# A change to a kernel

A Trainium2 kernel in Tile. Each change is traced through the code before it is run; then its result is given, and at the end why.

## The inputs

From the reference program:

~~~python
D_MODEL = 1024
BATCH = 1
SEQ = 1024
DEPTH = 1
DEC_BATCH = 8
DEC_SEQ = 1
PAST_LEN = 2048
PAGE_SIZE = 128
MIX_WIDTH = 2 * D_MODEL
SSD_WIDTH = MIX_WIDTH // 2
SSD_HEAD_DIM = 64
SSD_HEADS = SSD_WIDTH // SSD_HEAD_DIM
SSD_GROUPS = 4
SSD_HEADS_PER_GROUP = SSD_HEADS // SSD_GROUPS
SSD_STATE = 128
SSD_CHUNK = 128
CONV_W = 4
CONV_DIM = SSD_WIDTH + 2 * SSD_GROUPS * SSD_STATE
ATT_WIDTH = MIX_WIDTH // 4
ATT_HEAD_DIM = 64
ATT_HEADS = ATT_WIDTH // ATT_HEAD_DIM
DILATED_PAIRS = ((128, 1), (512, 4), (2048, 16))
MAX_WINDOW = 2048
ATT_BLOCK = 128
ROPE_THETA = 500000.0
ROPE_DIM = ATT_HEAD_DIM // 4
MEM_LEN = 256
CROSS_WIDTH = MIX_WIDTH // 4
CROSS_HEADS = 4
CROSS_HEAD_DIM = CROSS_WIDTH // CROSS_HEADS
NORM_EPS = 1e-6
N_IN = 2 * SSD_WIDTH + 2 * SSD_GROUPS * SSD_STATE + SSD_HEADS + 4 * ATT_WIDTH + 2 * CROSS_WIDTH
kernel_name = 'hymba_ssd_dilated_swa_memxattn_step'
F32 = jnp.float32
~~~

The reference program's inputs, by name, type and shape:

~~~text
x_prompt: float32 [1, 1024, 1024]
x_sample: float32 [8, 1, 1024]
mem_prompt: float32 [1, 256, 1024]
cache_win_k: float32 [1, 8, 2048, 8, 64]
cache_win_v: float32 [1, 8, 2048, 8, 64]
cache_mem_k: float32 [1, 8, 256, 4, 128]
cache_mem_v: float32 [1, 8, 256, 4, 128]
state_conv: float32 [1, 8, 3, 2048]
state_ssm: float32 [1, 8, 16, 64, 128]
pos_sample: int32 [8, 1]
ln_g: float32 [1, 1024]
w_in: float32 [1, 1024, 6160]
conv_w: float32 [1, 4, 2048]
conv_b: float32 [1, 2048]
dt_bias: float32 [1, 16]
a_log: float32 [1, 16]
d_skip: float32 [1, 16]
ssd_norm_g: float32 [1, 1024]
mem_norm_g: float32 [1, 1024]
w_mem_kv: float32 [1, 1024, 1024]
w_out: float32 [1, 2048, 1024]
final_norm_g: float32 [1024]
~~~

## The kernel

This version passes the check below. Parts that the changes do not touch are left out, as marked.

~~~python
import math
from collections import deque
from contextlib import ExitStack
import numpy as np
import concourse.bass as bass
import concourse.tile as tile
from concourse import mybir
from concourse._compat import with_exitstack
F32 = mybir.dt.float32
F32R = mybir.dt.float32r
I32 = mybir.dt.int32
AF = mybir.ActivationFunctionType
ALU = mybir.AluOpType
AX = mybir.AxisListType
PSUM = bass.MemoryType.PSUM
DRAM = bass.MemoryType.DRAM
P = 128
D = 1024
S = 1024
NB = 8
NT = S // P
KT = D // P
TOK = S + NB
CH = TOK // 3
EPS = 1e-6
BIG = 1.0e30
HUGE = 3.0e38
C_Z, C_X, C_B, C_C, C_DT = 0, 1024, 2048, 2560, 3072
C_Q, C_K, C_V, C_GA, C_QC, C_GC = 3088, 3600, 4112, 4624, 5136, 5648
@with_exitstack
def hybrid_step(ctx: ExitStack, tc: tile.TileContext, i, o):
    nc = tc.nc
    PE, ACT, DVE, POOL, SP = nc.tensor, nc.scalar, nc.vector, nc.gpsimd, nc.sync
    const = ctx.enter_context(tc.tile_pool(name="const", bufs=1))
    dram = ctx.enter_context(tc.tile_pool(name="dram", bufs=1, space=DRAM))
    phase = {}
    def psum_phase(name, **bufs):
        if phase:
            phase["guard"].__exit__(None, None, None)
        phase["guard"] = tc.tile_pool(name="psum" + name, bufs=1, space=PSUM, reuse_waits="tile")
        phase["pool"], phase["bufs"] = phase["guard"].__enter__(), bufs
    def bank(tag, name):
        return phase["pool"].tile([P, 512], F32, tag=tag, name=name, bufs=phase["bufs"][tag])
    psum_phase("A", acc=2, sc=2, tp=2, o=2)
    def load(name, shape, dt=F32, src=None, pool=const):
        t = pool.tile(shape, dt, tag=name, name=name)
        late(SP.dma_start(t, i[name] if src is None else src))
        return t
    hold = []
    def late(ins):
        if hold:
            after(hold[0], ins)
    def as32(ap):
        return ap.bitcast(F32)
    def split(h, l, src, hi=ACT, lo=POOL, mid=None):
        if hi is ACT:
            ACT.copy(h, src)
        else:
            hi.tensor_copy(h, src)
        lo.tensor_tensor(l, src, as32(h), op=ALU.subtract)
    ident = const.tile([P, P], F32, tag="ident", name="ident")
    identr = const.tile([P, P], F32R, tag="identr", name="identr")
    nhalf = const.tile([P, 1], F32, tag="nhalf", name="nhalf")
    POOL.memset(nhalf, -0.5)
    def rstd(out, ss, n, scale, eps):
        POOL.tensor_scalar(out, ss, scale, eps, op0=ALU.mult, op1=ALU.add)
        POOL.tensor_tensor(out, out, nhalf[:n], op=ALU.pow)
    guards = {}
    def open_pool(name, side="left"):
        guards[name] = tc.tile_pool(name=name, bufs=1, side=side, reuse_waits="tile")
        return guards[name].__enter__()
    def close_pool(*names):
        for name in names:
            guards.pop(name).__exit__(None, None, None)
# ... lines 75 to 77 left out
    def add(name, prepare, work, bar=False):
        fill.append([name, prepare, work, None, bar])
    def spend(ns):
        now[0] += ns
        for b in list(background):
            if now[0] >= b[0]:
                wait = next(b[1], None)
                if wait is None:
                    background.remove(b)
                else:
                    b[0] = now[0] + wait
    def ahead(most=2):
        for n, x in enumerate(list(fill)[:most]):
            if x[3] is None and not (n and fill[0][4] and fill[0][0] != "weights"):
                x[3] = (x[1](),)
    def step():
        while item or fill:
            if not item:
                ahead()
                x = fill.popleft()
                item.append((x[0], x[2](*x[3])))
            ns = next(item[0][1], None)
            if ns is not None:
                spend(ns)
                return ns
            finished.add(item.pop()[0])
        return 0
    def until(name):
        while name not in finished:
            if not step():
                assert name in finished, name
    def drain():
        while step():
            pass
    def drive(main, ratio):
        owed = 0.0
        for ns in main:
            owed += -ns if ns < 0 else ns * ratio
            if ns > 0:
                spend(ns)
            while owed > 0:
                ns = step()
                if not ns:
                    owed = 0.0
                owed -= ns
    def later(ns, work):
        background.append([now[0] + ns, work])
    def settle():
        while background:
            b = min(background)
            now[0] = max(now[0], b[0])
            spend(0)
    def product():
        return next(x for x in reversed(nc.cur_bb.bb.instructions) if x.engine == mybir.EngineType.PE)
    def after(product, ins):
        sync = mybir.DependencyInfo(mybir.DependencyClass.Sync, mybir.DependencyReason.DATA)
        tc.add_manual_dep(ins.ins, product.name, sync, reason="pace")
    small = ctx.enter_context(tc.tile_pool(name="small", bufs=1))
    sm_ = lambda shape, tag: small.tile(shape, F32, tag=tag, name=tag)
# ... lines 137 to 139 left out
    cat_d = dram.tile([2, NT, P, 8, P], F32, tag="cat_d", name="cat_d")
    z_d = dram.tile([8, P, S], F32, tag="z_d", name="z_d")
    w2_ = open_pool("w2", "right")
    hp_ = open_pool("hpool", "right")
    hTh = hp_.tile([P, KT, TOK], F32R, tag="hTh", name="hTh")
    hTl = hp_.tile([P, KT, TOK], F32R, tag="hTl", name="hTl")
# ... lines 146 to 149 left out
    def wpiece(name, src, n, start=None):
        if name in ("k3", "v2", "v3"):
            raw = xp_.tile([P, D], F32, tag="x", name="raw_" + name, bufs=2).rearrange("p (k n) -> p k n", k=2)
        elif name in ("q2", "q3"):
            raw = xp_.tile([P, 4, 512], F32, tag="mth" if name == "q2" else "mtl", name="raw_" + name)[:, :2]
        else:
            raw = wp_.tile([P, 2, 512], F32, tag="raw", name="raw_" + name, bufs=2)
# ... lines 157 to 160 left out
        h = wp_.tile([P, 2, 512], F32R, tag="wh", name="wh_" + name, bufs=5)
        l = wp_.tile([P, 2, 512], F32R, tag="wl", name="wl_" + name, bufs=5)
        split(h[:, :, :n], l[:, :, :n], raw[:, :, :n], lo=DVE)
        return h, l
    def wslot(name, cols, start=None, pieces=range(4)):
        out = []
        for j in pieces:
            off, src = 0, []
            for c0, n in cols:
                src.append((i["w_in"][256 * j:256 * j + 256, c0:c0 + n], off))
                off += n
            out.append(wpiece(f"{name}{j}", src, off, start))
        return out
    def tok_major(ps, slot, xh, xl, n=512, middle=None):
        for kt in range(KT):
            if kt == KT // 2 and middle:
                middle()
            wh, wl = (t[:, kt % 2, :n] for t in slot[kt // 2])
            PE.matmul(ps, lhsT=xh(kt), rhs=wh, start=(kt == 0), stop=False)
            PE.matmul(ps, lhsT=xh(kt), rhs=wl, start=False, stop=(kt == KT - 1 and not xl))
            if xl:
                PE.matmul(ps, lhsT=xl(kt), rhs=wh, start=False, stop=(kt == KT - 1))
            spend(640.0 if xl else 427.0)
    low = [DVE]
    def fslot(name, c0, n=P, w=None, start=None):
        raw = w2_.tile([P, KT, P], F32, tag="fraw", name="raw_" + name, bufs=2)[:, :, :n]
        load = SP.dma_start(raw, (i["w_in"] if w is None else w)[:, c0:c0 + n].rearrange("(k p) n -> p k n", p=P))
        if start:
            after(start, load)
        h = w2_.tile([P, KT, P], F32R, tag="fwh", name="wh_" + name, bufs=2)[:, :, :n]
        l = w2_.tile([P, KT, P], F32R, tag="fwl", name="wl_" + name, bufs=2)[:, :, :n]
        split(h, l, raw, lo=low[0])
        return h, l
    q_d = dram.tile([S, 512], F32, tag="q_d", name="q_d")
    def gain(name, pool):
        t = pool.tile([P, D], F32, tag="gain", name=name)
        SP.dma_start(t, i[name].unsqueeze(0).to_broadcast([P, D]))
        return t
    def norm_T(pool, name, src, n, g, dh, dl):
        x = pool.tile([P, D], F32, tag="x", name="x_" + name, bufs=2)[:n]
        SP.dma_start(x, src)
        sq = pool.tile([P, D], F32, tag="xsq", name="xsq_" + name)[:n]
        ss = pool.tile([P, 1], F32, tag="ss", name="ss_" + name, bufs=2)[:n]
        ACT.activation(sq, x, AF.Square, accum_out=ss)
        rs = pool.tile([P, 1], F32, tag="rs", name="rs_" + name, bufs=2)[:n]
# ... lines 206 to 216 left out
    def gain_of(name):
        def get():
            if name not in gains:
                gains[name] = gain(name, xp_)
            return gains[name]
        return get
    norms = {}
    def norm_start(T):
        if T in range(NT + 1):
            cs = slice(T * P, T * P + P) if T < NT else slice(S, TOK)
            src = i["x_prompt"][cs] if T < NT else i["x_sample"]
            high, low = (hTh[:, :, cs], hTl[:, :, cs]) if T < NT else (hTs[:, :, :NB], hTs[:, :, NB:])
            norms[T] = norm_T(xp_, f"{T}", src, cs.stop - cs.start, gain_of("ln_g"), high, low)
        elif T in ("m0", "m1"):
            ms = slice(int(T[1]) * P, int(T[1]) * P + P)
            norms[T] = norm_T(xp_, T, i["mem_prompt"][ms], P, gain_of("mem_norm_g"), mth[:, :, ms], mtl[:, :, ms])
        if T in norms:
            next(norms[T])
    def norm_end(T):
        for _ in norms.pop(T, ()):
            pass
    hTs = xc_.tile([P, KT, 2 * NB], F32R, tag="hTs", name="hTs")
# ... lines 239 to 246 left out
    def rope(out, x, n, c, s, eng):
        t = xp_.tile([P, 4, 8, 8], F32, tag="ropet", name="ropet")[:n]
        cb, sb = (v.unsqueeze(1).to_broadcast([n, 8, 8]) for v in (c, s))
        x1, x2 = x[:, :, 0:8], x[:, :, 8:16]
        eng.tensor_tensor(t[:, 0], x1, cb, op=ALU.mult)
        eng.tensor_tensor(t[:, 1], x2, sb, op=ALU.mult)
        eng.tensor_tensor(t[:, 2], x2, cb, op=ALU.mult)
        eng.tensor_tensor(t[:, 3], x1, sb, op=ALU.mult)
        eng.tensor_tensor(out[:, :, 0:8], t[:, 0], t[:, 1], op=ALU.subtract)
        eng.tensor_tensor(out[:, :, 8:16], t[:, 2], t[:, 3], op=ALU.add)
    def feature_tile(name, c0, done, m=P):
        def work(wh, wl):
            for c in range(3):
                ps = bank("acc", f"{name}_{c}")[:m, :CH]
                cs = slice(c * CH, (c + 1) * CH)
                for kt in range(KT):
                    PE.matmul(ps, lhsT=wh[:, kt], rhs=hTh[:, kt, cs], start=(kt == 0), stop=False)
                    PE.matmul(ps, lhsT=wl[:, kt], rhs=hTh[:, kt, cs], start=False, stop=False)
                    PE.matmul(ps, lhsT=wh[:, kt], rhs=hTl[:, kt, cs], start=False, stop=(kt == KT - 1))
                    if kt == KT - 1:
                        done(ps, c, cs)
                    yield 437.0
        add(name, lambda: fslot(name, c0, m), lambda slot: work(*slot))
    def gate(acc, key, kt, gs, name):
        def done(ps, c, cs):
            t = gp_.tile([P, CH], F32, tag="gt", name=f"gt_{name}{c}", bufs=2)
            g = gp_.tile([P, CH], F32, tag="gg", name=f"gg_{name}{c}", bufs=3)
            ACT.activation(t, ps, AF.Tanh, scale=0.5)
            DVE.scalar_tensor_tensor(g, t, 1.0, ps, op0=ALU.add, op1=ALU.mult)
            n = min(cs.stop, S) - cs.start
            assert key in finished, key
            a = acc[kt % 4]
            v = a[:, cs.start:cs.start + n]
            POOL.tensor_tensor(v, v, g[:, :n], op=ALU.mult)
            if n < CH:
                POOL.tensor_scalar(gs, g[:, n:], 0.5, None, op0=ALU.mult)
                SP.dma_start(cat_d[0, :, :, kt].rearrange("t p n -> p t n"), a.rearrange("p (t n) -> p t n", n=P))
        return done
    def z_tile(f):
        zs_ = []
        def done(ps, c, cs):
            if c == 0:
                zs_.append(gp_.tile([P, S], F32, tag="z", name=f"z{f}"))
            z = zs_[0]
            t = gp_.tile([P, CH], F32, tag="gt", name=f"tz{f}{c}", bufs=2)
            ACT.activation(t, ps, AF.Tanh, scale=0.5)
            n = min(cs.stop, S) - cs.start
            DVE.scalar_tensor_tensor(z[:, cs.start:cs.start + n], t[:, :n], 1.0, ps[:, :n], op0=ALU.add, op1=ALU.mult)
            if n < CH:
                DVE.scalar_tensor_tensor(zs[:, f], t[:, n:], 1.0, ps[:, n:], op0=ALU.add, op1=ALU.mult)
                SP.dma_start(z_d[f], z)
        feature_tile(f"z{f}", C_Z + P * f, done)
    def sample_attention(b_, name, H, sets, q_rows, rows_k, rows_v, scale, new, out):
        hd, R = 512 // H, NB * H
        t_ = lambda shape, tag, bufs=1: b_.tile(shape, F32, tag=tag, name=tag + name, bufs=bufs)
        wide = lambda tag, bufs: b_.tile([P, 512], F32, tag=tag, name=tag + name, bufs=bufs)
# ... lines 303 to 313 left out
        W = sets * P + (NB if new else 0)
# ... lines 315 to 348 left out
        tp = bank("tp", f"sP{name}")
# ... lines 350 to 362 left out
        def load_v(n):
            if n < len(order):
                g, s_, c = order[n]
                tiles[n] = wide("kt", 5)
                SP.dma_start(tiles[n], rows_v(4 * g + c, s_))
# ... lines 368 to 389 left out
    CS = 128 ** -0.5
# ... lines 391 to 393 left out
    def sample_cross(b_):
        qc_d = dram.tile([NB, 512], F32, tag="qc_d", name="qc_d")
        tp = bank("tp", "qcT")
        for c in range(4):
            PE.transpose(tp[:NB, c * P:(c + 1) * P], qcs[:, c], ident)
        qcr = b_.tile([NB, 512], F32, tag="qcr", name="qcr")
        DVE.tensor_copy(qcr, tp[:NB])
        SP.dma_start(qc_d, qcr)
        mem = lambda a: lambda b, s_: a[b, s_ * P:(s_ + 1) * P]
        yield from sample_attention(b_, "m", 4, 2, qc_d, mem(ck), mem(cv), CS, None, oXs)
    def samples():
        yield from sample_attention(sa_, "w", 8, 3, qs_d, win(wk), win(wv), 0.125, (o["win_k_s"], o["win_v_s"], 3.0), oAs)
        while "qc3" not in finished:
            yield 1000.0
        yield from sample_cross(sa_)
    qs_d = dram.tile([NB, 512], F32, tag="qs_d", name="qs_d")
    mth = xp_.tile([P, KT, 256], F32R, tag="mth", name="mth")
    mtl = xp_.tile([P, KT, 256], F32R, tag="mtl", name="mtl")
    def join(out, ps, low):
        DVE.tensor_copy(out[:2 * NB], ps[:2 * NB])
        SP.dma_start(low, out[NB:2 * NB])
        DVE.tensor_tensor(out[:NB], out[:NB], low, op=ALU.add)
    def token_tile(name, T, out, row, middle=None):
# ... lines 417 to 419 left out
        t = xp_.tile([P, 512], F32, tag="qkv", name=f"{name}sb{T}", bufs=2)
# ... lines 421 to 423 left out
        else:
            tok_major(ps[:2 * NB], slot, lambda kt: hTs[:, kt], None)
            join(t, ps, xp_.tile([P, D], F32, tag="xsq", name=f"{name}low")[:NB, :512])
# ... lines 427 to 433 left out
    def memory_tile(f, slot):
        wh, wl = slot
        ps = bank("acc", f"mem{f}")[:, :256]
        for kt in range(KT):
            PE.matmul(ps, lhsT=wh[:, kt], rhs=mth[:, kt], start=(kt == 0), stop=False)
            PE.matmul(ps, lhsT=wl[:, kt], rhs=mth[:, kt], start=False, stop=False)
            PE.matmul(ps, lhsT=wh[:, kt], rhs=mtl[:, kt], start=False, stop=(kt == KT - 1))
        t = xp_.tile([P, 512], F32, tag="qkv", name=f"mkv{f}", bufs=2)[:, :256]
        DVE.tensor_copy(t, ps)
        SP.dma_start(o["mem_k" if f < 4 else "mem_v"][:, f % 4], t)
        spend(2600.0)
    def next_norm(T):
        def middle():
            norm_start(T + 2)
            norm_end(T + 1)
            if T + 1 == NT:
                for k, t in enumerate((hTh, hTl)):
                    POOL.tensor_copy(t[:, :, S:], hTs[:, :, k * NB:(k + 1) * NB])
        return middle
# ... lines 453 to 456 left out
    posf = xc_.tile([NB, 1], F32, tag="posf", name="posf")
    DVE.tensor_copy(posf, pos)
    ang = xc_.tile([NB, 8], F32, tag="ang", name="ang")
    DVE.tensor_scalar(ang, inv, posf, None, op0=ALU.mult)
    turn = xc_.tile([NB, 8], F32, tag="turn", name="turn")
    turni = xc_.tile([NB, 8], I32, tag="turni", name="turni")
# ... lines 463 to 465 left out
    red = xc_.tile([NB, 8], F32, tag="red", name="red")
# ... lines 467 to 471 left out
    for sign in (1.0, -1.0):
        over = xc_.tile([NB, 8], F32, tag=f"over{sign}", name="over")
# ... lines 474 to 476 left out
    sin_s = xc_.tile([NB, 8], F32, tag="sin_s", name="sin_s")
    cos_s = xc_.tile([NB, 8], F32, tag="cos_s", name="cos_s")
    halfpi = xc_.tile([NB, 1], F32, tag="halfpi", name="halfpi")
    POOL.memset(halfpi, math.pi / 2)
    ACT.activation(sin_s, red, AF.Sin)
    neg = xc_.tile([NB, 8], F32, tag="neg", name="neg")
    DVE.tensor_scalar(neg, red, -1.0, None, op0=ALU.mult)
    DVE.tensor_tensor(neg, neg, red, op=ALU.max)
    ACT.activation(cos_s, neg, AF.Sin, scale=-1.0, bias=halfpi)
    xsr, dts, nega, dsk = sm_([P, 16, NB], "xsr"), sm_([NB, 16], "dts"), sm_([P, 16], "nega"), sm_([P, 8], "dsk")
    ng = load("ssd_norm_g", [P, 8], pool=small)
    cw, cb = load("conv_w", [P, 16, 4], pool=small), load("conv_b", [P, 16], pool=small)
    tri = load("tri", [P, P], pool=small)
    ones = sm_([P, P], "ones")
    for h in range(2):
        late(SP.dma_start(dsk[64 * h:64 * h + 64], i["d_skip"].rearrange("(t h) -> h t", h=2)[h].unsqueeze(0).to_broadcast([64, 8])))
    POOL.tensor_scalar(cw, cw, 0.5, None, op0=ALU.mult)
    POOL.tensor_scalar(cb, cb, 0.5, None, op0=ALU.mult)
    POOL.memset(ones, 1.0)
    sel = load("sel", [32, 16], pool=small)
    selr = small.tile([32, 16], F32R, tag="selr", name="selr")
    ACT.copy(selr, sel)
    dtb = sm_([P, 16], "dtb")
    late(SP.dma_start(dtb, i["dt_bias"].unsqueeze(0).to_broadcast([P, 16])))
    late(SP.dma_start(nega, i["a_log"].unsqueeze(0).to_broadcast([P, 16])))
    ACT.activation(nega, nega, AF.Exp)
    POOL.tensor_scalar(nega, nega, -1.0, None, op0=ALU.mult)
    for T in range(1, NT + 1):
        if T == NT:
            norm_start("m0")
        token_tile("q", T, q_d, qs_d, next_norm(T))
        if T == 3:
            hold[0] = start = product()
    later(0, samples())
    slot = wslot("k", [(C_K, 512)], start)
    for T in (0, NT, *range(1, NT)):
        token_tile("k", T, o["win_k"], o["win_k_s"])
        if T == 5:
            start = product()
        if T == 0:
            norm_start("m1")
        elif T in (2, 4):
            norm_end(f"m{T // 2 - 1}")
    slot = wslot("v", [(C_V, 512)])
    mem_w = [fslot("m0", 0, w=i["w_mem_kv"], start=start)]
    for T in (0, NT, *range(1, NT)):
        token_tile("v", T, o["win_v"], o["win_v_s"])
        if T < NT:
            if T < NT - 1:
                mem_w.append(fslot(f"m{T + 1}", P * (T + 1), w=i["w_mem_kv"], start=product()))
            memory_tile(T, mem_w.pop(0))
    hold.clear()
    close_pool("wpool", "xpool", "xcpool")
    gp_ = open_pool("gp")
    ca_ = open_pool("cacc")
    cp_ = open_pool("cpool")
    mkh = cp_.tile([P, 4, 256], F32R, tag="mkh", name="mkh")
    mkl = cp_.tile([P, 4, 256], F32R, tag="mkl", name="mkl")
    mvh = cp_.tile([P, 2, 4, P], F32R, tag="mvh", name="mvh")
    mvl = cp_.tile([P, 2, 4, P], F32R, tag="mvl", name="mvl")
    q_c, cacc = {}, {}
    def q_tile(c):
        def done(ps, n, cs):
            if n == 0:
                q_c[c] = [cp_.tile([P, S], F32R, tag=t, name=f"{t}{c}", bufs=3) for t in ("qch", "qcl")]
            qh, ql = q_c[c]
            e = min(cs.stop, S) - cs.start
            split(qh[:, cs.start:cs.start + e], ql[:, cs.start:cs.start + e], ps[:, :e], lo=DVE)
            if e < CH:
                DVE.tensor_copy(qcs[:, c], ps[:, e:])
        feature_tile(f"qc{c}", C_QC + P * c, done)
    def cross_attention():
        units = [(c, b, t) for c in range(4) for b in range(2) for t in range(2)]
        ps, pts, N = {}, {}, len(units)
        for n in range(N + 3):
            if n < N:
                c, b, t = units[n]
                until(f"qc{c}")
                qh, ql = q_c[c]
                sc = bank("sc", f"csc{n}")
                mx = cp_.tile([P, 3, 2], F32, tag="cmx", name=f"cmx{n}", bufs=4)
                p = ps[n] = cp_.tile([P, 2, 256], F32, tag="cp", name=f"cp{n}", bufs=3)
                for k in range(2):
                    T = 4 * b + 2 * t + k
                    v, cs = sc[:, 256 * k:256 * k + 256], slice(T * P, (T + 1) * P)
                    PE.matmul(v, lhsT=qh[:, cs], rhs=mkh[:, c], start=True, stop=False)
                    PE.matmul(v, lhsT=ql[:, cs], rhs=mkh[:, c], start=False, stop=False)
                    PE.matmul(v, lhsT=qh[:, cs], rhs=mkl[:, c], start=False, stop=True)
                DVE.tensor_reduce(mx[:, 0], sc.rearrange("p (k n) -> p k n", k=2), axis=AX.X, op=ALU.max)
                DVE.tensor_scalar(mx[:, 1], mx[:, 0], -CS, None, op0=ALU.mult)
                for k in range(2):
                    ACT.activation(p[:, k], sc[:, 256 * k:256 * k + 256], AF.Exp, scale=CS, bias=mx[:, 1, k:k + 1], accum_out=mx[:, 2, k:k + 1])
                DVE.reciprocal(mx[:, 2], mx[:, 2])
                for k in range(2):
                    DVE.tensor_scalar(p[:, k], p[:, k], mx[:, 2, k:k + 1], 0.5, op0=ALU.mult, op1=ALU.mult)
                yield 640.0
            if 2 <= n < N + 2:
                tp = bank("tp", f"cpT{n}").rearrange("p (m q) -> p m q", m=2)
                p = ps.pop(n - 2)
                for k in range(2):
                    for m in range(2):
                        PE.transpose(tp[:, m, k * P:(k + 1) * P], p[:, k, m * P:(m + 1) * P], ident)
                pts[n - 2] = [cp_.tile([P, 2, 256], F32R, tag=x, name=f"{x}{n}", bufs=2) for x in ("cpth", "cptl")]
                split(*pts[n - 2], tp, lo=DVE)
                yield 436.0
            if n >= 3:
                c, b, t = units[n - 3]
                if t == 0:
                    ob = bank("o", f"co{c}{b}")
                ph, pl = pts.pop(n - 3)
                v = ob[:, 256 * t:256 * t + 256]
                for m in range(2):
                    PE.matmul(v, lhsT=mvh[:, m, c], rhs=ph[:, m], start=(m == 0), stop=False)
                    PE.matmul(v, lhsT=mvl[:, m, c], rhs=ph[:, m], start=False, stop=False)
                    PE.matmul(v, lhsT=mvh[:, m, c], rhs=pl[:, m], start=False, stop=(m == 1))
                if t == 1:
                    if b == 0:
                        cacc[c] = ca_.tile([P, S], F32, tag="cacc", name=f"cacc{c}", bufs=4)
                    ACT.copy(cacc[c][:, 512 * b:512 * b + 512], ob)
                    if b == 1:
                        finished.add(f"cross{c}")
                yield 645.0
    for c in range(3):
        q_tile(c)
    for f in range(8):
        t = cp_.tile([P, 256], F32, tag="mkr", name=f"mkr{f}", bufs=2)
        SP.dma_start(t, o["mem_k" if f < 4 else "mem_v"][:, f % 4])
        if f < 4:
            split(mkh[:, f], mkl[:, f], t)
        else:
            if f == 4:
                until("qc1")
            tp = bank("tp", f"mvT{f}")
            for m in range(2):
                PE.transpose(tp[:, m * P:(m + 1) * P], t[:, m * P:(m + 1) * P], ident)
            for _ in range(3):
                step()
            split(mvh[:, :, f - 4], mvl[:, :, f - 4], tp[:, :256].rearrange("p (m d) -> p m d", m=2), lo=DVE)
    gates = lambda c: feature_tile(f"gc{c}", C_GC + P * c, gate(cacc, f"cross{c}", 4 + c, gsX[:, c], f"x{c}"))
    q_tile(3)
    z_tile(0)
    for c in range(4):
        gates(c)
    z_tile(1)
    until("qc2")
    drive(cross_attention(), 1.1)
    until("gc3")
    settle()
    close_pool("cpool", "cacc", "saw")
    psum_phase("B2", acc=2, sc=2, tp=2, o=2)
    ap_ = open_pool("apool")
    mask1, mask3 = load("mask1", [P, 256], pool=ap_), load("mask3", [P, P], pool=ap_)
    selw = load("selw", [16, 8, P], pool=ap_)
    ml_d = dram.tile([4, 96, P], F32, tag="ml_d", name="ml_d")
    aacc = {}
    kl, halves = [], [slice(64 * h, 64 * h + 64) for h in range(2)]
    for h in range(2):
        kl.append(ap_.tile([P, S], F32R, tag=f"kl{h}", name=f"kl{h}"))
        POOL.memset(as32(kl[h][halves[1 - h]]), 0.0)
    raw_qk, qk = {}, {}
    def load_qk(hp, c):
        hs = slice(hp * P, (hp + 1) * P)
        raw_qk[hp, c] = [ap_.tile([P, 4, 2, 64], F32, tag=t, name=f"{t}_{hp}{c}") for t in ("qt", "kt")]
        for t, src in zip(raw_qk[hp, c], (q_d, o["win_k"])):
            SP.dma_start(t, src[512 * c:512 * c + 512, hs].rearrange("(c p) (h d) -> p c h d", p=P, h=2))
    def split_qk(hp, c):
        qt, kt = raw_qk.pop((hp, c))
        qs4 = ap_.tile([P, 4, 4, 64], F32R, tag="qs4", name=f"qs4_{hp}{c}")
        ks4 = ap_.tile([P, 4, 2, 2, 64], F32R, tag="ks4", name=f"ks4_{hp}{c}")
        kls = ap_.tile([P, 4, 2, 64], F32R, tag="kls", name=f"kls_{hp}{c}")
        ACT.copy(qs4[:, :, 0:4:3], qt)
        POOL.tensor_tensor(qs4[:, :, 1:3], qt, as32(qs4[:, :, 0:4:3]), op=ALU.subtract)
        ACT.copy(ks4.rearrange("p c h t d -> p (c h) t d"),
                 kt.rearrange("p c h d -> p (c h) d").unsqueeze(2).to_broadcast([P, 8, 2, 64]))
        POOL.tensor_tensor(kls, kt, as32(ks4[:, :, :, 0]), op=ALU.subtract)
        qk[hp, c] = qs4, ks4, kls
    def window_attention(hp):
        hs = slice(hp * P, (hp + 1) * P)
        big = lambda tag, dt=F32, bufs=1: ap_.tile([P, S], dt, tag=tag, name=f"{tag}_{hp}", bufs=bufs)
        q2, q4, kk = ([big(f"{t}{h}", F32R) for h in range(2)] for t in ("q2", "q4", "kk"))
        win_v = o["win_v"][:, hs]
        if (hp, 0) not in qk:
            load_qk(hp, 0)
            split_qk(hp, 0)
            yield -12000.0
        for c in range(2):
            rows = slice(512 * c, 512 * c + 512)
            if c == 1:
                yield -3500.0
            if c == 0:
                load_qk(hp, 1)
            qs4, ks4, kls = qk.pop((hp, c))
            qv, kv, lv = (t.rearrange(s) for t, s in ((qs4, "p c b d -> p c (b d)"), (ks4, "p c h t d -> p c h (t d)"), (kls, "p c h d -> p c (h d)")))
            for dst, src in ((q2[0], lambda b: qv[:, b, 0:P]), (kk[0], lambda b: kv[:, b, 0]), (q2[1], lambda b: qv[:, b, P:2 * P]),
                             (kk[1], lambda b: kv[:, b, 1]), (None, lambda b: lv[:, b])):
                tp = bank("tp", f"qkT_{hp}{c}")
                for b in range(4):
                    PE.transpose(tp[:, b * P:(b + 1) * P].bitcast(F32R), src(b), identr)
                if dst is None:
                    for h in range(2):
                        ACT.copy(kl[h][halves[h], rows], tp[halves[h]])
                else:
                    ACT.copy(dst[:, rows], tp)
                    if dst in q2:
                        DVE.tensor_copy(q4[q2.index(dst)].rearrange("p (r c m) -> p r c m", r=4, c=2)[:, :, c], tp.rearrange("p (m r) -> p r m", r=4))
                yield 336.0
            if c == 0:
                split_qk(hp, 1)
        v1, v2, v3 = (ap_.tile([P, 8, P], F32, tag=f"v{n}", name=f"v{n}_{hp}") for n in range(3))
        SP.dma_start(v1, win_v.rearrange("(b p) d -> p b d", p=P))
        for b in range(2):
            SP.dma_start(v2[:, 4 * b:4 * b + 4], win_v[512 * b:512 * b + 512].rearrange("(p r) d -> p r d", r=4))
        SP.dma_start(v3, win_v.rearrange("(p r) d -> p r d", r=8))
        ml = ap_.tile([P, 2, 2, 3, 8], F32, tag="ml", name=f"ml_{hp}")
        acc = ap_.tile([P, 8, 3, P], F32, tag="acc", name=f"acc_{hp}")
        by4 = lambda t: t.rearrange("p (r m) -> p r m", r=4)
        units = []
        for T in range(8):
            first = max(T - 1, 0)
            units.append((0, T, q2, lambda t, T=T: t[:, 128 * T:128 * T + 128], lambda t, T=T, f=first: t[:, 128 * f:128 * T + 128],
                          [(v1, t) for t in range(first, T + 1)]))
        for b in range(2):
            for r in range(4):
                units.append((1, r * 2 + b, q4, lambda t, r=r, b=b: by4(t)[:, r, 128 * b:128 * b + 128], lambda t, r=r, b=b: t[:, r:512 * b + 512:4],
                              [(v2, 4 * t + r) for t in range(b + 1)]))
        for r in range(8):
            units.append((2, r, q4, lambda t, r=r: by4(t)[:, r % 4, r // 4::2], lambda t, r=r: t[:, r::8], [(v3, r)]))
        ps, pts, ob, N = {}, {}, None, len(units)
        def scores(n):
            nonlocal ob
            if n < N:
                pair, u, q, qs_, ks_, vts = units[n]
                w = len(vts) * P
                mask = mask3 if pair == 2 else mask1[:, 256 - w:]
                sc = bank("sc", f"sc_{hp}{n}").rearrange("p (h k) -> p h k", h=2)
                for h in range(2):
                    PE.matmul(sc[:, h, :w], lhsT=qs_(q[h]), rhs=ks_(kk[h]), start=True, stop=False)
                    PE.matmul(sc[:, h, :w], lhsT=qs_(q[h]), rhs=ks_(kl[h]), start=False, stop=True)
                for h in range(2):
                    p = ps[n, h] = ap_.tile([P, 256], F32, tag="p", name=f"p_{hp}{n}{h}", bufs=8)
                    mx, den = ml[:, 0, h, pair, u:u + 1], ml[:, 1, h, pair, u:u + 1]
                    DVE.tensor_tensor_reduce(out=p[:, :w], in0=sc[:, h, :w], in1=mask, scale=-0.125, scalar=HUGE,
                                             op0=ALU.add, op1=ALU.min, accum_out=mx)
                    ACT.activation(p[:, :w], p[:, :w], AF.Exp, scale=-1.0, bias=mx, accum_out=den)
                return 4 * max(116.0, w / 2.4 + 12.0)
            return 0.0
        def transposed(n):
            nonlocal ob
            if 3 <= n < N + 3:
                k = len(units[n - 3][5])
                tp = bank("tp", f"pT_{hp}{n}").rearrange("p (h k) -> p h k", h=2)
                pt = pts[n - 3] = ap_.tile([P, 2, 256], F32, tag="pt", name=f"pt_{hp}{n}", bufs=3)
                for h in range(2):
                    p = ps.pop((n - 3, h))
                    for t in range(k):
                        PE.transpose(tp[:, h, t * P:(t + 1) * P], p[:, t * P:(t + 1) * P], ident)
                DVE.tensor_copy(pt[:, :, :k * P], tp[:, :, :k * P])
                return 218.0 * k
            return 0.0
        def values(n):
            nonlocal ob
            if n >= 5:
                m = n - 5
                pair, vts, pt = units[m][0], units[m][5], pts.pop(m)
                if m % 4 == 0:
                    ob = bank("o", f"o_{hp}{m}").rearrange("p (b q) -> p b q", b=4)
                for t, (v, b) in enumerate(vts):
                    for h in range(2):
                        PE.matmul(ob[halves[h], m % 4], lhsT=v[:, b, halves[h]], rhs=pt[:, h, t * P:(t + 1) * P],
                                  start=(t == 0), stop=(t == len(vts) - 1), skip_group_check=True)
                if m % 4 == 3:
                    g = m // 4 % 2
                    if pair == 0:
                        dst, src = acc[:, 4 * g:4 * g + 4, 0], ob
                    elif pair == 1:
                        dst = acc[:, 4 * g:4 * g + 4, 1].rearrange("p t (i r) -> p r t i", r=4)
                        src = ob.rearrange("p r (t i) -> p r t i", t=4)
                    else:
                        dst = acc[:, :, 2].rearrange("p t (i r) -> p r t i", r=8)[:, 4 * g:4 * g + 4]
                        src = ob.rearrange("p r (t i) -> p r t i", t=8)
                    ACT.copy(dst, src)
                return 218.0 * len(vts)
            return 0.0
        for n in range(N + 5):
            if hp < 3 and n == 14:
                load_qk(hp + 1, 0)
            if hp < 3 and n == 18:
                split_qk(hp + 1, 0)
            for work in ((scores, values), (transposed,)):
                ns = sum(w(n) for w in work)
                if ns:
                    yield ns
        later(0.0, merge(hp, ml, acc))
    def merge(hp, ml, acc):
        tp = bank("tp", f"mlT_{hp}")
        PE.transpose(tp[:96, :P], ml.rearrange("p a h r u -> p (a h r u)"), ident)
        mlT = ap_.tile([96, P], F32, tag="mlT", name=f"mlT_{hp}", bufs=1)
        DVE.tensor_copy(mlT, tp[:96, :P])
        SP.dma_start(ml_d[hp], mlT)
        rb = ap_.tile([16, 2, 3, P], F32, tag="rb", name=f"rb_{hp}", bufs=1)
        for a in range(2):
            src = ml_d[hp, a * 48:(a + 1) * 48].rearrange("(h r u) n -> r h (u n)", h=2, r=3)
            SP.dma_start(rb[:, a, 0], src[0].rearrange("h (t n) -> h t n", t=8))
            for h in range(2):
                SP.dma_start(rb[8 * h:8 * h + 8, a, 1], src[1, h].rearrange("(r t m) -> t r m", r=4, t=8))
                SP.dma_start(rb[8 * h:8 * h + 8, a, 2], src[2, h].rearrange("(r t m) -> t r m", r=8, t=8))
        nat = ap_.tile([16, 2, 3, P], F32, tag="nat", name=f"nat_{hp}", bufs=1)
        POOL.tensor_copy(nat[:, :, 0], rb[:, :, 0])
        for a in range(2):
            POOL.tensor_copy(nat[:, a, 1].rearrange("p (m r) -> p r m", r=4), rb[:, a, 1].rearrange("p (r m) -> p r m", r=4))
            POOL.tensor_copy(nat[:, a, 2].rearrange("p (m r) -> p r m", r=8), rb[:, a, 2].rearrange("p (r m) -> p r m", r=8))
        mm = ap_.tile([16, P], F32, tag="mm", name=f"mm_{hp}", bufs=1)
        wt = ap_.tile([16, 3, P], F32, tag="wt", name=f"wt_{hp}", bufs=1)
        DVE.tensor_tensor(mm, nat[:, 0, 0], nat[:, 0, 1], op=ALU.min)
        DVE.tensor_tensor(mm, mm, nat[:, 0, 2], op=ALU.min)
        bc = lambda t: t.unsqueeze(1).to_broadcast([16, 3, P])
        DVE.tensor_tensor(wt, bc(mm), nat[:, 0], op=ALU.subtract)
        ACT.activation(wt, wt, AF.Exp)
        DVE.tensor_tensor(nat[:, 1], wt, nat[:, 1], op=ALU.mult)
        DVE.tensor_tensor(mm, nat[:, 1, 0], nat[:, 1, 1], op=ALU.add)
        DVE.tensor_tensor(mm, mm, nat[:, 1, 2], op=ALU.add)
        DVE.reciprocal(mm, mm)
        DVE.scalar_tensor_tensor(wt, wt, 0.5, bc(mm), op0=ALU.mult, op1=ALU.mult)
        yield 13000.0
        flat_ = lambda t: t.rearrange("p k n -> p (k n)")
        for T in range(8):
            wb = bank("o", f"wb_{hp}{T}")[:, :3 * P]
            PE.matmul(wb, lhsT=selw[:, T], rhs=flat_(wt), start=True, stop=True)
            DVE.tensor_tensor(flat_(acc[:, T]), flat_(acc[:, T]), wb, op=ALU.mult)
            yield 650.0
        aacc[hp] = ap_.tile([P, S], F32, tag="att", name=f"att_{hp}")
        out_ = aacc[hp].rearrange("p (t n) -> p t n", n=P)
        for half in (slice(0, 4), slice(4, 8)):
            POOL.tensor_tensor(acc[:, half, 0], acc[:, half, 0], acc[:, half, 1], op=ALU.add)
            DVE.tensor_tensor(out_[:, half], acc[:, half, 0], acc[:, half, 2], op=ALU.add)
        finished.add(f"att{hp}")
    low[0] = POOL
    def projections(names):
        for name in names.split():
            n = int(name[-1])
            if name[0] == "z":
                z_tile(n)
            else:
                feature_tile(name, C_GA + P * n, gate(aacc, f"att{n}", n, gsA[:, n], f"a{n}"))
    for hp, names in enumerate(("z2 z3", "z4 ga0", "z5 ga1", "z6 ga2")):
        projections(names)
        drive(window_attention(hp), 0.8)
    drain()
    projections("z7 ga3")
    until("z7")
    settle()
    drain()
    DVE.tensor_tensor(catAXs[:, :4], oAs, gsA, op=ALU.mult)
    DVE.tensor_tensor(catAXs[:, 4:], oXs, gsX, op=ALU.mult)
    close_pool("apool", "gp")
    psum_phase("C", acc=2, sc=2, tp=3, o=1)
    zp_ = open_pool("zpool")
    cvA_ = open_pool("convA")
    cv_ = open_pool("conv")
    sc_ = open_pool("scpool")
    cvB_ = open_pool("convB")
    dp_ = open_pool("dpool", "right")
    one = lambda shape, tag, dt=F32: sc_.tile(shape, dt, tag=tag, name=tag)
    tmp = lambda shape, tag, dt=F32: dp_.tile(shape, dt, tag=tag, name=tag)
    dtT = zp_.tile([P, TOK], F32, tag="zt", name="dtT", bufs=3)[:32]
    dt, acs, dtd, cd = one([P, 9, 16], "dt"), *(one([P, 8, 16], n) for n in ("acs", "dtd", "cd"))
    nacs = one([P, 8, 16], "nacs")
    rows = one([32, S], "rows", F32R)
    flat = lambda t: t.rearrange("p t h -> p (t h)")
    def dt_slot():
        raw = w2_.tile([P, KT, P], F32, tag="fraw", name="raw_dt", bufs=2)[:, :, :16]
        SP.dma_start(raw, i["w_in"][:, C_DT:C_DT + 16].rearrange("(k p) n -> p k n", p=P))
        w = w2_.tile([P, KT, P], F32R, tag="fwh", name="w_dt", bufs=2)[:, :, :32]
        split(w[:, :, :16], w[:, :, 16:], raw, lo=DVE)
        return w
    def dt_raw(w):
        for c in range(3):
            ps = bank("acc", f"dt_{c}")[:32, :CH]
            cs = slice(c * CH, (c + 1) * CH)
            for kt in range(KT):
                PE.matmul(ps, lhsT=w[:, kt], rhs=hTh[:, kt, cs], start=(kt == 0), stop=False)
                PE.matmul(ps, lhsT=w[:, kt], rhs=hTl[:, kt, cs], start=False, stop=(kt == KT - 1))
                yield 290.0
            ACT.copy(dtT[:, cs], ps)
        later(4000.0, dt_work())
    def dt_work():
        u = tmp([P, 9, 16], "dtu")
        tp = bank("tp", "dtt")
        for T in range(9):
            n = P if T < 8 else NB
            PE.transpose(tp[:n, 32 * T:32 * T + 32], dtT[:, T * P:T * P + n], ident[:32, :32])
        DVE.memset(u[:, 8], 0.0)
        v = tp[:, :256].rearrange("p (t a h) -> p t a h", a=2, h=16)
        DVE.tensor_tensor(u[:, :8], v[:, :, 0], dtb.unsqueeze(1).to_broadcast([P, 8, 16]), op=ALU.add)
        DVE.tensor_tensor(u[:, :8], v[:, :, 1], u[:, :8], op=ALU.add)
        DVE.tensor_tensor(u[:NB, 8], tp[:NB, 256:272], dtb[:NB], op=ALU.add)
        DVE.tensor_tensor(u[:NB, 8], tp[:NB, 272:288], u[:NB, 8], op=ALU.add)
        e, s_, q_, pl = (tmp([P, 9, 16], f"dt{n}") for n in "esqp")
        DVE.tensor_scalar(e, u, -1.0, None, op0=ALU.mult)
        DVE.tensor_tensor(e, e, u, op=ALU.min)
        ACT.activation(e, e, AF.Exp)
        DVE.tensor_scalar(s_, e, 2.0, None, op0=ALU.add)
        DVE.reciprocal(s_, s_)
        DVE.tensor_tensor(s_, s_, e, op=ALU.mult)
        DVE.tensor_tensor(q_, s_, s_, op=ALU.mult)
        DVE.tensor_scalar(pl, q_, 1.0 / 17, None, op0=ALU.mult)
        for k in range(15, 1, -2):
            DVE.scalar_tensor_tensor(pl, pl, 1.0 / k, q_, op0=ALU.add, op1=ALU.mult)
        DVE.scalar_tensor_tensor(pl, pl, 1.0, s_, op0=ALU.add, op1=ALU.mult)
        DVE.tensor_scalar(u, u, 0.0, None, op0=ALU.max)
        DVE.scalar_tensor_tensor(dt, pl, 2.0, u, op0=ALU.mult, op1=ALU.add)
        DVE.tensor_copy(dts, dt[:NB, 8])
        adt = tmp([P, 8, 16], "adt")
        DVE.tensor_tensor(adt, dt[:, :8], nega.unsqueeze(1).to_broadcast([P, 8, 16]), op=ALU.mult)
        yield 11000.0
        cs_p, tot_p = bank("sc", "cs_p"), bank("sc", "tot_p")
        PE.matmul(cs_p[:, :P], lhsT=tri, rhs=flat(adt), start=True, stop=True)
        PE.matmul(tot_p[:, :P], lhsT=ones, rhs=flat(adt), start=True, stop=True)
        DVE.tensor_copy(flat(acs), cs_p[:, :P])
        POOL.tensor_scalar(nacs, acs, -1.0, None, op0=ALU.mult)
        DVE.tensor_tensor(flat(dtd), tot_p[:, :P], flat(acs), op=ALU.subtract)
        ACT.activation(cd, tot_p[:, :P].rearrange("p (t h) -> p t h", h=16), AF.Exp)
        ACT.activation(dtd, dtd, AF.Exp)
        DVE.tensor_tensor(dtd, dtd, dt[:, :8], op=ALU.mult)
        ac2 = tmp([P, 8, 2, 16], "ac2", F32R)
        split(ac2[:, :, 0], ac2[:, :, 1], acs)
        yield 1500.0
        for b in range(2):
            tp = bank("tp", f"rows{b}")
            for T in range(4):
                PE.transpose(tp[:32, T * P:(T + 1) * P].bitcast(F32R), ac2[:, 4 * b + T].rearrange("p a h -> p (a h)"), identr)
            DVE.tensor_copy(rows[:, 512 * b:512 * b + 512], tp[:32])
    cvp = one([P, 16, 3], "cvp")
    ss_d = dram.tile([4, S], F32, tag="ss_d", name="ss_d")
    rs_d = dram.tile([4, S], F32, tag="rs_d", name="rs_d")
    def conv_tile(ft, pool, key):
        state = []
        def done(ps, c, cs):
            if c == 0:
                state.append(cv_.tile([P, 3 + TOK], F32, tag="xb", name=f"xb{ft}", bufs=2))
                POOL.memset(state[0][:, 0:3], 0.0)
            xb = state[0]
            ACT.copy(xb[:, 3 + cs.start:3 + cs.stop], ps)
            if c < 2:
                return
            POOL.tensor_copy(cvp[:, ft], xb[:, S:S + 3])
            POOL.tensor_copy(xsr[:, ft], xb[:, 3 + S:])
            xc = xconv[key] = pool.tile([P, S], F32, tag=key[0], name=f"xc{ft}")
            ACT.activation(xc, xb[:, 3:3 + S], AF.Identity, scale=cw[:, ft, 3:4], bias=cb[:, ft:ft + 1])
            for k in range(3):
                DVE.scalar_tensor_tensor(xc, xb[:, k:k + S], cw[:, ft, k:k + 1], xc, op0=ALU.mult, op1=ALU.add)
            for b in range(2):
                half = slice(512 * b, 512 * b + 512)
                t = cv_.tile([P, 512], F32, tag="tanh", name=f"th{ft}{b}")
                ACT.activation(t, xc[:, half], AF.Tanh)
                DVE.scalar_tensor_tensor(xc[:, half], t, 1.0, xc[:, half], op0=ALU.add, op1=ALU.mult)
        feature_tile(f"conv{ft}", C_X + P * ft, done)
    xconv = {}
    def conv_group(g):
        pool = (cvA_, cvB_)[g % 2]
        for key, ft in (("xB", 8 + g), ("x0", 2 * g), ("xC", 12 + g), ("x1", 2 * g + 1)):
            conv_tile(ft, pool, (key, g))
    def ssd_group(g):
        Bt, Ct = xconv["xB", g], xconv["xC", g]
        xt = [xconv["x0", g], xconv["x1", g]]
        zt = {}
        for f in (2 * g, 2 * g + 1):
            zt[f] = zp_.tile([P, TOK], F32, tag="zt", name=f"zt{f}", bufs=3)[:, :S]
            SP.dma_start(zt[f], z_d[f])
        hs = slice(4 * g, 4 * g + 4)
        bc64 = lambda t, n=4: t.unsqueeze(2).to_broadcast([P, n, 64])
        cols = lambda T: slice(T * P, (T + 1) * P)
        halves = [slice(512 * b, 512 * b + 512) for b in range(2)]
        xds, xes, bts, sts, cbms, ms, cxs, st = {}, {}, {}, {}, {}, {}, {}, None
        sts[0] = None
        for k in range(14):
            if k < 8:
                T, c = k, cols(k)
                tp = bank("tp", f"xT{g}{T}")
                for n, t in enumerate((xt[0], xt[1], Bt)):
                    PE.transpose(tp[:, cols(n)], t[:, c], ident)
                x4 = tp[:, :256].rearrange("p (h d) -> p h d", h=4)
                xds[T] = sp_.tile([P, 4, 64], F32, tag="xdt", name=f"xdt{g}{T}", bufs=8)
                DVE.tensor_tensor(xds[T], x4, bc64(dt[:, T, hs]), op=ALU.mult)
                xes[T] = sp_.tile([P, 4, 64], F32, tag="xdd", name=f"xdd{g}{T}", bufs=3)
                DVE.tensor_tensor(xes[T], x4, bc64(dtd[:, T, hs]), op=ALU.mult)
                bts[T] = sp_.tile([P, P], F32, tag="bt", name=f"bt{g}{T}", bufs=3)
                DVE.tensor_copy(bts[T], tp[:, 256:384])
                yield 327.0
            if k in (1, 5):
                b = k // 4
                cbp = bank("sc", f"cb{g}{b}")
                for T in range(4):
                    c = cols(4 * b + T)
                    PE.matmul(cbp[:, cols(T)], lhsT=Bt[:, c], rhs=Ct[:, c], start=True, stop=True)
                cbms[b] = sp_.tile([P, 4, P], F32, tag="cbm", name=f"cbm{g}{b}", bufs=2)
                DVE.tensor_tensor(cbms[b], cbp.rearrange("p (t l) -> p t l", t=4), tri.unsqueeze(1).to_broadcast([P, 4, P]), op=ALU.mult)
                yield 872.0
            if k >= 6:
                u = k - 6
                b, h = u // 4, u % 4
                jp, j = h // 2, h % 2
# ... lines 979 to 981 left out
                for n in range(4):
                    T = 4 * b + n
# ... lines 984 to 987 left out
                if j == 1:
                    f = 2 * g + jp
                    yt = sp_.tile([P, 512], F32, tag="yt", name=f"yt{g}{u}")
# ... lines 991 to 993 left out
            if 2 <= k < 10:
# ... lines 995 to 998 left out
                m = ms[u] = sp_.tile([P, 4, P], F32, tag="m", name=f"m{g}{u}", bufs=4)
# ... lines 1000 to 1004 left out
                cx = cxs[u] = sp_.tile([P, 512], F32, tag="cx", name=f"cx{g}{u}", bufs=3)
# ... lines 1006 to 1008 left out
            if 2 <= k < 10:
                T = k - 2
                sn = bank("tp", f"sn{g}{T}")[:, :256]
                PE.matmul(sn, lhsT=bts.pop(T), rhs=xes.pop(T).rearrange("p h d -> p (h d)"), start=True, stop=True)
                new = sp_.tile([P, 4, 64], F32, tag="st", name=f"st{g}{T}", bufs=8)
# ... lines 1014 to 1016 left out
                else:
                    stc = sp_.tile([P, 4, 64], F32, tag="stc", name=f"stc{g}{T}")
# ... lines 1019 to 1022 left out
        tp = bank("tp", f"fin{g}")
        for k in range(2):
            PE.transpose(tp[:, cols(k)], st[:, 2 * k:2 * k + 2].rearrange("p h d -> p (h d)"), ident)
        so = sp_.tile([P, 256], F32, tag="so", name=f"so{g}", bufs=1)
# ... lines 1027 to 1029 left out
    def group_norm(g, zt):
        sqs = {}
        for b in range(2):
            for f in range(2):
                sqs[b, f] = zp_.tile([P, 512], F32, tag="sq", name=f"sq{g}{b}{f}", bufs=4)
# ... lines 1035 to 1043 left out
        sr = zp_.tile([P, 256], F32, tag="sr", name=f"sr{g}", bufs=1)
# ... lines 1045 to 1047 left out
        rs = zp_.tile([P, 8], F32, tag="rs", name=f"rs{g}", bufs=1)
# ... lines 1049 to 1052 left out
        for b in range(2):
            half = slice(512 * b, 512 * b + 512)
            rb = zp_.tile([P, 512], F32, tag="rsb", name=f"rsb{g}{b}", bufs=1)
# ... lines 1056 to 1069 left out
    def out_piece(stage, half, q):
        r0 = 1024 * (1 - stage) + 256 * q
        name = f"oraw{stage}{half}{q}"
        if stage and (4 * half + q) % 3 == 2:
            raw = b_.tile([P, D], F32, tag="oraw", name=name)
        else:
            raw = cv_.tile([P, 3 + TOK], F32, tag="xb", name=name, bufs=2)
        raw = raw[:, :1024].rearrange("p (k n) -> p k n", k=2)
        SP.dma_start(raw, i["w_out"][r0:r0 + 256, 512 * half:512 * half + 512].rearrange("(k p) n -> p k n", p=P))
        wh = out["ow"].tile([P, 2, 512], F32R, tag="owh", name=f"owh{stage}{half}{q}", bufs=8)
        wl = out["ow"].tile([P, 2, 512], F32R, tag="owl", name=f"owl{stage}{half}{q}", bufs=8)
        split(wh, wl, raw, lo=DVE if stage or q % 2 else POOL)
        pieces[half, q] = wh, wl
    def out_chunk(stage, *Ts, fin=None):
        rows = lambda T: P if T < NT else NB
        def prepare():
            x = []
            for T in Ts:
                n = rows(T)
                if T < NT:
                    xh, xl = (w2_.tile([P, 8, P], F32R, tag=t, name=f"o{t}{stage}{T}", bufs=2) for t in ("fwh", "fwl"))
                else:
                    both = out["ow"].tile([P, 8, 2 * NB], F32R, tag="oxs", name=f"oxs{stage}")
                    xh, xl = both[:, :, :NB], both[:, :, NB:]
                if T < NT:
                    ct = w2_.tile([P, 8, P], F32, tag="fraw", name=f"oct{stage}{T}", bufs=2)
# ... lines 1096 to 1100 left out
                if stage == 1:
                    xt = fin.tile([P, D], F32, tag="ox", name=f"ox{T}", bufs=2)[:n]
# ... lines 1103 to 1106 left out
        def norm(T, sq):
            n, y = rows(T), yo[T][:rows(T)]
            if T == NT:
                sq = fin.tile([P, D], F32, tag="ox", name="olow", bufs=2)[:n]
                SP.dma_start(sq, yo[T][NB:2 * NB])
                DVE.tensor_tensor(y, y, sq, op=ALU.add)
            ss = fin.tile([P, 2], F32, tag="oss", name=f"oss{T}", bufs=2)[:n]
# ... lines 1114 to 1122 left out
        def work(xs):
            for half in range(2):
# ... lines 1125 to 1128 left out
                for at, (kt, n) in enumerate(steps):
                    T = Ts[n]
# ... lines 1131 to 1150 left out
    def open_out(_):
        close_pool("hpool")
        out["ow"] = open_pool("ow", "right")
        yo.extend(cvA_.tile([P, D], F32, tag=t, name=f"yo{T}") for T, t in enumerate(("xB", "x0", "xC", "x1")))
        out_chunk(0, 0, 1)
        for T in range(2, N1):
# ... lines 1157 to 1163 left out
        for _ in range(50):
            yield 500.0
    for g in range(3):
# ... lines 1167 to 1169 left out
        until(f"conv{9 + g}")
        drive(ssd_group(g), (2.0, 2.0, 2.9)[g])
    xs_d = dram.tile([NB, 1024], F32, tag="xs_d", name="xs_d")
    bc_d = dram.tile([2, NB, 512], F32, tag="bc_d", name="bc_d")
    dt_d = dram.tile([NB, 16], F32, tag="dt_d", name="dt_d")
    def sample_conv():
        all_ = zp_.tile([P, TOK], F32, tag="zt", name="sconv", bufs=3)
# ... lines 1177 to 1193 left out
        for q in range(4):
# ... lines 1195 to 1197 left out
            row = cv_.tile([P, 512], F32, tag="tanh", name=f"xrow{q}")[:NB]
# ... lines 1199 to 1203 left out
    later(12000.0, sample_conv())
    drive(ssd_group(3), 1.5)
    close_pool("spool", "convB", "scpool")
    def sample_ssm(b_):
        t_ = lambda shape, tag, bufs=1: b_.tile(shape, F32, tag=tag, name=tag, bufs=bufs)
# ... lines 1209 to 1221 left out
        y_d = dram.tile([NB, 1024], F32, tag="y_d", name="y_d")
# ... lines 1223 to 1247 left out
        tp = bank("tp", "ysT")
# ... lines 1249 to 1267 left out
    yo += [op2.tile([P, D], F32, tag=f"yo{T}", name=f"yo{T}") for T in range(N1, NT + 1)]
# ... lines 1269 to 1272 left out
    def next_weights(_):
        for half in range(2):
            for q in range(4):
                out_piece(1, half, q)
        yield from ()
# ... lines 1278 to 1285 left out
IN_SHAPES = ["x_prompt", "x_sample", "mem_prompt", "cache_win_k", "cache_win_v", "cache_mem_k", "cache_mem_v",
             "state_conv", "state_ssm", "pos_sample", "ln_g", "w_in", "conv_w", "conv_b", "dt_bias", "a_log",
             "d_skip", "ssd_norm_g", "mem_norm_g", "w_mem_kv", "w_out", "final_norm_g"]
OUTS = {
# ... lines 1290 to 1293 left out
def feature_tiles(a):
    a = a.reshape(a.shape[:-1] + (a.shape[-1] // P, P))
    return np.ascontiguousarray(np.moveaxis(a, (-1, -2), (0, 1)))
def arrays_in(inp):
# ... lines 1298 to 1325 left out
    out["sel"] = np.tile(np.eye(16, dtype=np.float32), (2, 1))
    return {n: np.ascontiguousarray(v) for n, v in out.items()}
def kernel(**inputs):
# ... lines 1329 to 1332 left out
    i = {n: nc.dram_tensor(n, a.shape, mybir.dt.from_np(a.dtype), kind="ExternalInput").ap() for n, a in arrays.items()}
    o = {n: nc.dram_tensor("o_" + n, s, F32, kind="ExternalOutput").ap() for n, s in OUTS.items()}
# ... lines 1335 to 1350 left out
~~~

## The check

Each version is built for the chip and then run in the instruction-level simulator with its race detector on. The run must end, and the outputs must be finite and agree with the reference within bounds. A version can fail by a data race, a semaphore race, a deadlock, NaN or inf, wrong values, a read of memory that it has not written, or a refusal by the build. The simulator fills memory that was never written with NaN and refuses most reads of bytes that still belong to an earlier tile. Tile gives a tile its slot at its first write; tiles of one tag take their slots in the order in which the code first writes them, while other ready work may be reordered; a deadlock over slots is found when the kernel is built.

## Change 1, to the kernel above

~~~diff
--- before.py
+++ after.py
@@ -636,7 +636,7 @@
     raw_qk, qk = {}, {}
     def load_qk(hp, c):
         hs = slice(hp * P, (hp + 1) * P)
-        raw_qk[hp, c] = [ap_.tile([P, 4, 2, 64], F32, tag=t, name=f"{t}_{hp}{c}") for t in ("qt", "kt")]
+        raw_qk[hp, c] = [ap_.tile([P, 4, 2, 64], F32, tag=t, name=f"{t}_{hp}{c}", bufs=2) for t in ("qt", "kt")]
         for t, src in zip(raw_qk[hp, c], (q_d, o["win_k"])):
             SP.dma_start(t, src[512 * c:512 * c + 512, hs].rearrange("(c p) (h d) -> p c h d", p=P, h=2))
     def split_qk(hp, c):
@@ -797,7 +797,7 @@
         DVE.tensor_tensor(mm, mm, nat[:, 1, 2], op=ALU.add)
         DVE.reciprocal(mm, mm)
         DVE.scalar_tensor_tensor(wt, wt, 0.5, bc(mm), op0=ALU.mult, op1=ALU.mult)
-        yield 13000.0
+        yield 16000.0
         flat_ = lambda t: t.rearrange("p k n -> p (k n)")
         for T in range(8):
             wb = bank("o", f"wb_{hp}{T}")[:, :3 * P]
@@ -820,7 +820,7 @@
                 feature_tile(name, C_GA + P * n, gate(aacc, f"att{n}", n, gsA[:, n], f"a{n}"))
     for hp, names in enumerate(("z2 z3", "z4 ga0", "z5 ga1", "z6 ga2")):
         projections(names)
-        drive(window_attention(hp), 0.8)
+        drive(window_attention(hp), 0.65)
     drain()
     projections("z7 ga3")
     until("z7")
~~~

### Trace

1. The hunks in order:
 - `load_qk`: tags `qt` and `kt` in `apool` go from one slot to two. Each tile is [P,4,2,64] F32.
 - `merge`: the first pause goes from 13000 to 16000. It delays the `wb` banks (tag `o`), the multiplies of `acc`, the writes of `att`, and `finished.add("att…")`.
 - `drive(window_attention(hp), …)`: the ratio falls from 0.8 to 0.65, so fewer filler steps run per unit of attention.

2. Operands of hunk 1. The DMAs write both raw tiles, and `split_qk` pops the same key before reading. The order is load(0,0), split, load(0,1), split, and later load(hp+1,0) at n=14 with its split at n=18. Each reader finds its own writer, so no data fault arises.

3. Does the space still fit? One tile is 4·2·64·4 = 2048 bytes, so growth is 4096. `apool` before the change, in bytes:
 - masks 1536, selw 4096, kl 8192, qt/kt 4096
 - qs4 4096, ks4 4096, kls 2048
 - q2/q4/kk 24576, v 12288, ml 384, acc 12288
 - p 8192, pt 6144, mlT 512, rb 3072, nat 3072, mm 512, wt 1536, att 4096

 The total is 104832.

4. Pools open beside it:
 - `hpool`: 2·8·1032·4 = 66048
 - `w2`: 3 tags · 2 · 4096 = 24576
 - `gp`: gt 2752, gg 4128, z 4096, together 10976
 - `const`: about 1056 with padding
 - printed `small` tiles: xsr 512, dts 64, nega 64, dsk 32, ng 32, cw 256, cb 64, tri 512, ones 512, sel 64, selr 64, dtb 64, together 2240

 The sum is 209728 before and 213824 after. The Trainium skill's SBUF page gives 224 KiB active less a 16 KiB descriptor scratch, about 208 KiB, or 212992 bytes. The old kernel fits by 3264 on printed lines. The new one is 832 over, before lines 137 to 139, which are left out and may add resident sample tiles. `close_pool("apool", "gp")` comes only after the attention, and `hTh` is still read by `feature_tile`, so these pools coexist.

5. Hunks 2 and 3: does `assert key in finished` still hold for ga0? In hp=1 the fill is z4 then ga0. The first gate `done` comes at filler step 32, after 31·437 = 13547. Attention time is then (13547−3500)/0.65 = 15457, so the clock is near 29004. `merge(0)` needs 16000+8·650 = 21200 plus rounding of each resume, near 24000. The assertion holds.

6. Does `merge(0)` still leave `acc` in time? `acc` has one slot. The first write of `acc_1` is `ACT.copy(dst, src)` at n=8 (m=3). Main time before it is 10·336 = 3360, scores 3787, transposes 1962 and values 1090, in all 10199. At 0.65, filler is 6629+3500 = 10129, so the clock is 20328 to about 20765. With the old numbers it is near 21858, against a merge of 18200 plus rounding.

7. The new merge starts at the first spend, 336, so wb0 comes no earlier than 16336. Spends in this region are 437, 436 and about 911, so a 650 pause lasts at least 873. wb7 comes no earlier than 22447, probably near 23300, and the final adds no earlier than 23320. Thus `acc_1` is written in the code before `acc_0` has had its last reads.

8. Can reordering rescue it? Tag `o` has two banks. `ob` for m=0 is held until that copy, which waits for `acc_0`. At n=9, clock about 22550 to 22990, `ob` for m=4 takes the other bank, and its copy waits behind the same slot. wb7, probably coming after it, then has no bank, while `acc_0` needs wb7's multiply for its release. That is a likely slot cycle. If wb7 came just before m=4, ready work might be reordered around it.

9. Later heads: each owes at least 19418+3500 = 22918 against two tiles of 20976, so the fill empties and the timing repeats. hp=0 owes 34918 against about 31027 and also empties.

10. Weighing: the overflow is present on every schedule and belongs to pool placement, which would come before scheduling meets the likely `acc`/`o` cycle. The margin rests on the roughly stated usable size. The forecast is a build refusal for lack of space, with the slot deadlock as second candidate.

Verdict before the run: the build refuses it (chance of passing: 4 in 100).

### Result

The version was refused by the build.

~~~text
ValueError: Not enough space for pool "apool" with 106.375 kb per partition, max_allocated=0 in MemoryType.SB. There was 104.03125 kb per partition left
  Pool allocated at kernel.py:71
  line 1336, in kernel: hybrid_step(tc, i, o)
~~~

## Trying a fix

Steps 3, 4 and 10 found this overflow; step 3's old total of 104832 bytes plus 4096 is the message's 106.375 kb. Only 104.03125 kb remain, so 2400 bytes must go. `pt` needs two slots (2048), and `mm` can follow `mlT` (512). Steps 7 and 8 give the further `acc`/`o` danger, also mended.

~~~diff
--- before.py
+++ after.py
@@ -726,5 +726,5 @@
                 k = len(units[n - 3][5])
                 tp = bank("tp", f"pT_{hp}{n}").rearrange("p (h k) -> p h k", h=2)
-                pt = pts[n - 3] = ap_.tile([P, 2, 256], F32, tag="pt", name=f"pt_{hp}{n}", bufs=3)
+                pt = pts[n - 3] = ap_.tile([P, 2, 256], F32, tag="pt", name=f"pt_{hp}{n}", bufs=2)
                 for h in range(2):
                     p = ps.pop((n - 3, h))
@@ -759,4 +759,6 @@
             return 0.0
         for n in range(N + 5):
+            while hp and n == 8 and f"att{hp - 1}" not in finished:
+                yield 650.0
             if hp < 3 and n == 14:
                 load_qk(hp + 1, 0)
@@ -786,5 +788,5 @@
             POOL.tensor_copy(nat[:, a, 1].rearrange("p (m r) -> p r m", r=4), rb[:, a, 1].rearrange("p (r m) -> p r m", r=4))
             POOL.tensor_copy(nat[:, a, 2].rearrange("p (m r) -> p r m", r=8), rb[:, a, 2].rearrange("p (r m) -> p r m", r=8))
-        mm = ap_.tile([16, P], F32, tag="mm", name=f"mm_{hp}", bufs=1)
+        mm = ap_.tile([16, P], F32, tag="mlT", name=f"mm_{hp}", bufs=1)
         wt = ap_.tile([16, 3, P], F32, tag="wt", name=f"wt_{hp}", bufs=1)
         DVE.tensor_tensor(mm, nat[:, 0, 0], nat[:, 0, 1], op=ALU.min)
~~~

The pool falls to 106368 bytes against 106528. `values(n)` reads `pt` of n-5 before `transposed(n)` writes that of n-3, so two slots suffice; `mlT` is stored before `mm` is written. The loop at n=8 emits the last reads of the old `acc` before the new first write, while `wb` turns over in the other `o` bank. The 160 spare bytes and the shifted pacing are the remaining risks, both small; both raw slots and both new pacing numbers stay. Chance of passing: 86 in 100.

The patched version passed the check.

The run confirms that the smaller pool fits, with the arithmetic's 160 spare bytes, and that no slot deadlock arises; the patched version was not run on a chip. It cures the overflow and keeps every line of the change. It gives up the third `pt` slot and, where the merge is late, overlap between its tail and the units from n=8. No run tested that loop alone, so its need is unproven. `wt` could also have taken the slot of `rb`, for 1536 bytes; with the 512 of `mm` that is 2048, so this alone would not have saved the third `pt` slot.

## Why change 1 failed

The rule comes from the message: a pool must fit in the bytes left per partition when it is placed. Before the change `apool` fitted with 1696 bytes to spare, less than one tile of `qt` or `kt`. The space is short because `hpool`, `w2`, `gp`, `const` and `small` are still open beside it.

On a chip. The build refuses this version, so no program exists and nothing reaches a chip.

The trace in hindsight. The forecast was right. Steps 3 and 4 decided it, and both hold. Step 4's overrun of 832 bytes came from printed lines alone and said so; the message gives 2400. The difference of 1568 bytes is likely residents in omitted lines, if the limit is the 212992 bytes taken from the Trainium skill. Steps 6 to 9 named a likely second fault, a cycle of `acc` and `o`, resting partly on estimated clock rounding. The patched version keeps the late merge but holds back the first write of the next `acc` in the code until the merge has ended, so that cycle cannot form. Whether it is real without the loop was not run.

To carry over. When a change adds a slot to a tag, sum the whole pool in bytes and add every pool still open when it is placed, on both sides. If it also delays a merge, check which slots and PSUM banks that merge must release before the next unit needs them.
